# A change to a kernel

A Trainium2 kernel in Tile. Each change is traced through the code before it is run; then its result is given, and at the end why.

## The inputs

From the reference program:

~~~python
D_MODEL = 1024
BATCH = 1
SEQ = 512
DEPTH = 2
DEC_BATCH = 8
DEC_SEQ = 1
PAST_LEN = 4096
PAGE_SIZE = 128
H_A = 4
DK_A = 64
DV_A = 64
W_A = H_A * DV_A
CHUNK_A = 64
MIN_F = 1e-20
H_B = 8
Q_LORA = 384
KV_LORA = 256
NOPE_DIM = 64
ROPE_DIM = 32
V_DIM = 64
W_B = H_B * V_DIM
ROPE_BASE = 10000.0
Q_BLOCK = 128
SM_SCALE = (NOPE_DIM + ROPE_DIM) ** -0.5
MASK_VALUE = -1e30
W_C = 256
G_C = 4
CONV_W = 3
MIX_WIDTH = W_A + W_B + W_C
FFN_HIDDEN = -(-8 * D_MODEL // (3 * 256)) * 256
EPS = 1e-6
A_Q = 0
A_F = A_Q + H_A * DK_A
A_I = A_F + H_A * DK_A
A_G = A_I + W_A
B_Q = A_G + W_A
B_KV = B_Q + Q_LORA
B_R = B_KV + KV_LORA
C_B = B_R + ROPE_DIM
C_C = C_B + W_C
C_H = C_C + W_C
IN_WIDTH = C_H + W_C
kernel_name = 'hymba_hgrn2_mla_shortconv_step'
_drawn_inputs = setup_inputs
def setup_inputs(seed: int = 0) -> dict:
    key = jax.random.key(seed)
    ks = jax.random.split(key, 26)
    n_pages = PAST_LEN // PAGE_SIZE
    n_pool = (5 * DEC_BATCH * n_pages + 3) // 4
    perm = jax.random.permutation(ks[0], n_pool)
    page_table = perm[:DEC_BATCH * n_pages].reshape(DEC_BATCH, n_pages).astype(jnp.int32)
    return {
        'x_prompt': _normal(ks[1], (BATCH, SEQ, D_MODEL), 1.0),
        'x_sample': _normal(ks[2], (DEC_BATCH, DEC_SEQ, D_MODEL), 1.0),
        'cache_kv_latent': _normal(ks[3], (DEPTH, n_pool, PAGE_SIZE, KV_LORA), 1.0),
        'cache_k_rope': _normal(ks[4], (DEPTH, n_pool, PAGE_SIZE, ROPE_DIM), 1.0),
        'state_hgrn': _normal(ks[5], (DEPTH, DEC_BATCH, H_A, DK_A, DV_A), 0.3),
        'state_conv': _normal(ks[6], (DEPTH, DEC_BATCH, CONV_W - 1, W_C), 1.0),
        'page_table': page_table,
        'norm_mix_g': _gain(ks[7], (DEPTH, D_MODEL)),
        'w_in': _normal(ks[8], (DEPTH, D_MODEL, IN_WIDTH), D_MODEL ** -0.5),
        'hgrn_lb': _gain(ks[9], (DEPTH, H_A * DK_A)),
        'hgrn_onorm_g': _gain(ks[10], (DEPTH, DV_A)),
        'mla_q_norm_g': _gain(ks[11], (DEPTH, Q_LORA)),
        'mla_w_q_up': _normal(ks[12], (DEPTH, Q_LORA, H_B, NOPE_DIM + ROPE_DIM), Q_LORA ** -0.5),
        'mla_kv_norm_g': _gain(ks[13], (DEPTH, KV_LORA)),
        'mla_w_kv_up': _normal(ks[14], (DEPTH, KV_LORA, H_B, NOPE_DIM + V_DIM), KV_LORA ** -0.5),
        'mla_q_head_g': _gain(ks[15], (DEPTH, NOPE_DIM + ROPE_DIM)),
        'mla_k_head_g': _gain(ks[16], (DEPTH, NOPE_DIM + ROPE_DIM)),
        'mla_onorm_g': _gain(ks[17], (DEPTH, W_B)),
        'conv_w': _normal(ks[18], (DEPTH, CONV_W, W_C), CONV_W ** -0.5),
        'conv_onorm_g': _gain(ks[19], (DEPTH, W_C)),
        'w_out': _normal(ks[20], (DEPTH, MIX_WIDTH, D_MODEL), MIX_WIDTH ** -0.5),
        'norm_ffn_g': _gain(ks[21], (DEPTH, D_MODEL)),
        'w_gate': _normal(ks[22], (DEPTH, D_MODEL, FFN_HIDDEN), D_MODEL ** -0.5),
        'w_up': _normal(ks[23], (DEPTH, D_MODEL, FFN_HIDDEN), D_MODEL ** -0.5),
        'w_down': _normal(ks[24], (DEPTH, FFN_HIDDEN, D_MODEL), FFN_HIDDEN ** -0.5),
    }
def setup_inputs(seed=0):
    import zlib
    import numpy as np
    out = dict(_drawn_inputs(seed))
    spreads = {}
    factors = {}
    for name, (base, spread) in spreads.items():
        noise = np.random.default_rng([zlib.crc32(name.encode()), seed]).standard_normal(out[name].shape)
        drawn = base * np.exp(spread * noise) if base else spread * noise
        out[name] = __import__('jax').numpy.asarray(drawn.astype(out[name].dtype))
    for name, factor in factors.items():
        out[name] = (out[name] * factor).astype(out[name].dtype)
    return out
~~~

## The kernel

This version passes the check below. Parts that the changes do not touch are left out, as marked.

~~~python
from contextlib import ExitStack
import numpy as np
import concourse.bass as bass
import concourse.tile as tile
from concourse import mybir
F32 = mybir.dt.float32
F32R = mybir.dt.float32r
I32 = mybir.dt.int32
U32 = mybir.dt.uint32
AF = mybir.ActivationFunctionType
ALU = mybir.AluOpType
AX = mybir.AxisListType
PSUM = bass.MemoryType.PSUM
P = 128
D = 1024
L = 2
S = 512
NB = 8
T = S + NB
CH = T // 2
NPG = 32
PG = 128
POOL_N = 320
PAST = NPG * PG
LAT = 256
ROPE = 32
FF = 22
EPS = 1e-6
MIN_F = 1e-20
LN_SPLIT = 2.0 ** -40
SCALE = 96 ** -0.5
NEG = -1e30
Z_F, Z_Q, Z_G, Z_I, Z_CQ, Z_CKV, Z_R, Z_B, Z_C, Z_H = 0, 2, 4, 6, 8, 11, 13, 14, 16, 18
NZ = 20
G_MIX, G_FFN, G_QN, G_KVN, G_QH, G_KN, G_KR, G_BO, G_HO, G_CO, G_CW, G_LB = 0, 8, 16, 19, 21, 23, 24, 25, 29, 30, 32, 38
NG = 42
C_ID, C_ONE, C_SE, C_SO, C_CM, C_SH = [128 * i for i in range(6)]
C_EPS = C_SH + 8 + 64
NC_ = C_EPS + 1
M_ONE, M_B64, M_BQE, M_BQO, M_BR = [128 * i for i in range(5)]
NM = 640
NLEV = 7
HRATE, ARATE = 0.98, 0.96
HSTEP, ASTEP = 3, 5
HOFF = (0, 2, 4, 9, 10)
AOFF = (0, 1, 2, 4, 6, 7, 9)
FILL1 = [1, 1, 1, 1, 1, 1, 0, 1, 1, 0, 1, 1, 1] + [0] * 8 + [0, 1, 0, 1]
FILL2 = [1, 1, 1, 1, 2, 2, 2]
LAST = 8
EARLY = 1
EARLY0 = 0
AH2 = 2
NPOP = 2
NH = 4
TFIRST = 7
PREP = 24
ZSEQ = "s Q e1 v0 v1 G0 v2 v3 G1 z2 e0 H k0 z3 k1 z4 k2 A k3 S z5"
PVW = 2
NNAT = 6
NCT = 3
def constants():
    c = np.zeros((P, NC_), np.float32)
    i = np.arange(P)
    c[:, C_ID:C_ID + P] = np.eye(P)
    c[:, C_ONE:C_ONE + P] = 1.0
    same = (i[:, None] % 32 == i[None, :] % 32).astype(np.float32)
    c[:, C_SE:C_SE + P] = same * (i[:, None] >= 64)
    c[:, C_SO:C_SO + P] = same * (i[:, None] < 64)
    c[:, C_CM:C_CM + P] = np.where(i[None, :] <= i[:, None], 0.0, NEG)
    c[:, C_SH:C_SH + 8] = i[:, None] % 32 == np.arange(8)[None, :]
    c[0:8, C_SH + 8:C_SH + 72] = np.repeat(np.eye(8), 8, axis=1).reshape(8, 64)
    c[:, C_EPS] = EPS
    m = np.zeros((P, NM), np.float32)
    m[:, M_ONE:M_ONE + P] = 1.0
    m[:, M_B64:M_B64 + P] = (i[:, None] // 64 == i[None, :] // 64) / 64.0
    m[0:64, M_BQE:M_BQE + 64] = 1 / 64
    m[64:96, M_BQE + 64:M_BQE + P] = 1 / 32
    m[64:128, M_BQO + 64:M_BQO + P] = 1 / 64
    m[0:32, M_BQO:M_BQO + 64] = 1 / 32
    m[0:32, M_BR:M_BR + P] = 1 / 32
    return c, m
def tables():
    inv = np.power(np.float32(10000.0), -np.arange(16, dtype=np.float32) / np.float32(16))
    pos = np.concatenate([np.arange(S), np.full(NB, PAST)]).astype(np.float32)
    ang = (inv.astype(np.float32)[:, None] * pos[None, :]).astype(np.float32).astype(np.float64)
    cos, sin = np.cos(ang).astype(np.float32), np.sin(ang).astype(np.float32)
    co = np.concatenate([cos, cos])
    si = np.concatenate([-sin, sin])
    one = np.ones((64, T), np.float32)
    return np.concatenate([
        np.concatenate([one, co, si]),
        np.concatenate([co, si, one]),
        np.concatenate([co, si, co, si]),
    ], axis=1)
def level_masks():
    s = np.arange(P)[:, None] % 64
    t = np.arange(64)[None, :]
    out = np.zeros((P, NLEV, 64), np.float32)
    out[:, 0] = s == t
    top = np.floor(np.log2(np.maximum(s ^ t, 1))).astype(int)
    for lev in range(1, NLEV):
        out[:, lev] = (s < t) & (top == lev - 1)
    return out
def layouts(inp):
    a = {k: np.asarray(v) for k, v in inp.items()}
    def kt(w):
        l, r, c = w.shape
        return w.reshape(l, r // P, P, c // P, P).transpose(0, 3, 2, 1, 4).reshape(l, c // P, P, r)
    def col(v):
        return v.reshape(L, -1, P).transpose(0, 2, 1)
    o = {}
    x = np.concatenate([a['x_prompt'].reshape(S, D), a['x_sample'].reshape(NB, D)])
    o['x'] = x.T.reshape(8, P, T).transpose(1, 0, 2)
    w = a['w_in']
    r = w[:, :, 1664:1696]
    rs = np.concatenate([r[:, :, 16:32], r[:, :, 0:16]], axis=2)
    o['w_in'] = kt(np.concatenate([
        w[:, :, 256:512], w[:, :, 0:256], w[:, :, 768:1024], w[:, :, 512:768], w[:, :, 1024:1408], w[:, :, 1408:1664],
        r, rs, r, rs, w[:, :, 1696:2464]], axis=2))
    o['w_out'] = kt(a['w_out'])
    o['w_gate'] = kt(a['w_gate'])
# ... lines 122 to 124 left out
    qn, qr = q[..., 0:64], q[..., 64:96]
    qs = np.concatenate([qr[..., 16:32], qr[..., 0:16]], axis=-1)
    ev = np.concatenate([qn, qr, qs], axis=-1)
    od = np.concatenate([qr, qs, qn], axis=-1)
    q = np.where((np.arange(8) % 2 == 0)[None, None, :, None], ev, od)
    o['w_q_up'] = kt(q.reshape(L, 384, 1024))
    kv = a['mla_w_kv_up']
# ... lines 132 to 141 left out
    def rot(v):
        return np.concatenate([v[:, 64:96], v[:, 80:96], v[:, 64:80]], axis=1)
    g[:, :, G_QH] = np.concatenate([qg[:, 0:64], rot(qg)], axis=1)
    g[:, :, G_QH + 1] = np.concatenate([rot(qg), qg[:, 0:64]], axis=1)
    g[:, :, G_KN] = np.concatenate([kg[:, 0:64], kg[:, 0:64]], axis=1)
    g[:, :, G_KR] = np.concatenate([rot(kg), rot(kg)], axis=1)
    g[:, :, G_BO:G_BO + 4] = col(a['mla_onorm_g'])
    g[:, :, G_HO] = np.concatenate([a['hgrn_onorm_g']] * 2, axis=1)
    g[:, :, G_CO:G_CO + 2] = col(a['conv_onorm_g'])
    g[:, :, G_CW:G_CW + 6] = a['conv_w'].reshape(L, 3, 2, P).transpose(0, 3, 2, 1).reshape(L, P, 6)
    g[:, :, G_LB:G_LB + 4] = a['hgrn_lb'].reshape(L, 2, P).transpose(2, 0, 1).reshape(1, P, 4)
    o['gains'] = g
    o['ct'] = a['cache_kv_latent'].reshape(L, POOL_N, 64, 2, 2, P).transpose(0, 1, 5, 4, 3, 2).reshape(L, POOL_N, P, 2 * PG)
    o['cn'] = a['cache_kv_latent'].reshape(L, POOL_N * 64, 2 * LAT)
    o['krt'] = a['cache_k_rope'].reshape(L, POOL_N, 64, 2, ROPE).transpose(0, 1, 4, 3, 2).reshape(L, POOL_N * ROPE, PG)
    pt = a['page_table'].astype(np.int32)
    o['pages'] = pt.reshape(1, NB * NPG)
    o['pages2'] = np.repeat(pt.reshape(NB * NPG // 2, 2).T, 64, axis=0)
    o['pages4'] = np.repeat(pt.reshape(NB * 8, 4).T, 32, axis=0)
    o['st_h'] = a['state_hgrn'].reshape(L, NB, 2, P, 64).transpose(0, 3, 2, 1, 4)
    o['st_c'] = a['state_conv'].reshape(L, NB, 2, 2, P).transpose(0, 4, 3, 2, 1)
    o['consts'], o['mats'] = constants()
    o['tables'] = tables()
    o['levels'] = level_masks().reshape(P, NLEV * 64)
    i = np.arange(P, dtype=np.float32)
    o['rows'] = np.stack([i % 64, i % 32], axis=1)
    return {k: np.ascontiguousarray(v) for k, v in o.items()}
OUTS = {
    'y': (P, 8, T),
    'ckv': (L, P, 2, T),
    'kr': (L, ROPE, T),
    'hp': (L, P, 2, 64),
    'hs': (L, P, 2, NB, 64),
    'cp': (L, P, 2, 2),
    'cs': (L, P, 2, 2, NB),
}
def returned(r):
    y = r['y'].transpose(1, 0, 2).reshape(D, T).T
    ckv = r['ckv'].transpose(0, 2, 1, 3).reshape(L, LAT, T).transpose(0, 2, 1)
    kr = r['kr'].transpose(0, 2, 1)
    hp = r['hp'].reshape(L, 2, 64, 2, 64).transpose(0, 3, 1, 2, 4).reshape(L, 1, 4, 64, 64)
    hs = r['hs'].reshape(L, 2, 64, 2, NB, 64).transpose(0, 4, 3, 1, 2, 5).reshape(L, NB, 4, 64, 64)
    cp = r['cp'].transpose(0, 3, 2, 1).reshape(L, 1, 2, 256)
    cs = r['cs'].transpose(0, 4, 3, 2, 1).reshape(L, NB, 2, 256)
    c = np.ascontiguousarray
    return (c(y[:S].reshape(1, S, D)), c(y[S:].reshape(NB, 1, D)),
            c(ckv[:, :S].reshape(L, 1, S, LAT)), c(kr[:, :S].reshape(L, 1, S, ROPE)), c(hp), c(cp),
            c(ckv[:, S:].reshape(L, NB, 1, LAT)), c(kr[:, S:].reshape(L, NB, 1, ROPE)), c(hs), c(cs))
class Trunk:
    NT_SLOTS = 68
    NW_SLOTS = 10
    def __init__(self, tc, ctx, a):
        self.tc, self.nc, self.a = tc, tc.nc, a
        self.cp = ctx.enter_context(tc.tile_pool(name="const", bufs=1))
        self.pool = ctx.enter_context(tc.tile_pool(name="work", bufs=1))
        self.pp = ctx.enter_context(tc.tile_pool(name="psum", bufs=8, space=PSUM))
        self.n = 0
    def nm(self, s):
        self.n += 1
        return f"{s}_{self.n}"
    def t(self, name="t", dt=F32):
        return self.pool.tile([P, T], dt, tag="t", bufs=self.NT_SLOTS, name=self.nm(name))
    def w(self, name="w", dt=F32):
        return self.pool.tile([P, 1056], dt, tag="w", bufs=self.NW_SLOTS, name=self.nm(name))
    def s(self, name="s", dt=F32):
        return self.pool.tile([P, 256], dt, tag="s", bufs=16, name=self.nm(name))
    def y(self, name="y", dt=F32):
        return self.pool.tile([P, 64], dt, tag="y", bufs=16, name=self.nm(name))
    def ps(self, name="ps"):
        return self.pp.tile([P, 512], F32, tag="ps", bufs=4, name=self.nm(name))
    def pk(self, name="pk"):
        return self.pp.tile([P, 512], F32, tag="pk", bufs=4, name=self.nm(name))
    def bank2(self):
        return [self.pk("b0"), self.ps("b1")]
    def mm(self, out, lhsT, rhs, start=True, stop=True):
        self.nc.tensor.matmul(out, lhsT, rhs, start=start, stop=stop)
    def tt(self, out, a, b, op, e=None):
        (e or self.nc.vector).tensor_tensor(out=out, in0=a, in1=b, op=op)
    def stt(self, out, a, sc, b, op0=ALU.mult, op1=ALU.mult):
        self.nc.vector.scalar_tensor_tensor(out=out, in0=a, scalar=sc, in1=b, op0=op0, op1=op1)
    def ts(self, out, a, s1, s2=None, op0=ALU.mult, op1=ALU.add, e=None):
        if s2 is None:
            (e or self.nc.vector).tensor_scalar(out=out, in0=a, scalar1=s1, scalar2=None, op0=op0)
        else:
            (e or self.nc.vector).tensor_scalar(out=out, in0=a, scalar1=s1, scalar2=s2, op0=op0, op1=op1)
    def act(self, out, a, f, **k):
        self.nc.scalar.activation(out=out, in_=a, func=f, **k)
    def c(self, col, n=P, p0=0, p1=P):
        return self.consts[p0:p1, col:col + n]
    def g(self, col, p0=0, p1=P):
        return self.gains[p0:p1, col:col + 1]
    def split(self, hi, lo, src, e=None):
        if e is self.nc.scalar or e is None:
            self.act(hi, src, AF.Copy)
        else:
            e.tensor_copy(out=hi, in_=src)
        self.tt(lo, src, hi.bitcast(F32), ALU.subtract)
# ... lines 239 to 255 left out
    def rsqrt(self, srcs, inv, out, n):
        for _ in self.rsqrt_steps(srcs, inv, out, n):
            pass
    def halves(self, sq, e=None, n=T):
        hi, lo = self.t("sh", F32R), self.t("sl", F32R)
        self.act(hi[:, 0:n], sq[:, 0:n], AF.Copy)
        self.tt(lo[:, 0:n], sq[:, 0:n], hi[:, 0:n].bitcast(F32), ALU.subtract, e)
        return hi, lo
    def sums(self, out, mat, sq, c):
        for i, x in enumerate(sq):
            self.mm(out, self.mats[:, mat:mat + P], x[:, c], i == 0, i == 1)
    def stat(self, mat, sq):
        out = []
        for h in range(2):
            b = self.ps("stat") if h and self.spread else self.pk("stat")
            self.sums(b[:, 0:CH], mat, sq, slice(h * CH, (h + 1) * CH))
            out.append((b[:, 0:CH], h * CH, CH))
        return out
# ... lines 274 to 301 left out
    def w_tile(self, n, name, dt=F32):
        return self.t(name, dt) if n <= T else self.w(name, dt)
    def w_dma(self, i):
        if i >= self.limit or i in self.raw or i in self.high or i in self.got:
            return
        ap, n = self.items[i]
        r = self.w_tile(n, "wr")
        self.w_queue.dma_start(out=r[:, 0:n], in_=ap)
        self.raw[i] = r
    def w_hi(self, i):
        if i >= self.limit or i in self.high or i in self.got:
            return
        self.w_dma(i)
        n = self.items[i][1]
        r = self.raw.pop(i)
        hi = self.w_tile(n, "wh", F32R)
        if self.hi_engine is self.nc.scalar:
            self.act(hi[:, 0:n], r[:, 0:n], AF.Copy)
        else:
            self.hi_engine.tensor_copy(out=hi[:, 0:n], in_=r[:, 0:n])
        self.high[i] = (r, hi)
    def w_split(self, i):
        if i >= self.limit or i in self.got:
            return
        self.w_hi(i)
        n = self.items[i][1]
        r, hi = self.high.pop(i)
        lo = self.w_tile(n, "wl", F32R)
        self.tt(lo[:, 0:n], r[:, 0:n], hi[:, 0:n].bitcast(F32), ALU.subtract)
        self.got[i] = (hi, lo)
    def w_get(self, i):
        self.w_split(i)
        got = self.got.pop(i)
        for n in range(1, self.ahead + 1):
            self.w_split(i + n)
        if self.early:
            self.w_hi(i + self.ahead + 1)
        self.w_dma(i + self.ahead + 1 + self.early)
        return got
    def dense(self, wt, acts, k0, nk, banks, total, halves=(0, 1)):
        hi, lo = wt
        for k in range(nk):
            kk = k0 + k
            ah, al = acts[kk]
            wh, wl = hi[:, k * P:(k + 1) * P], lo[:, k * P:(k + 1) * P]
            for n, (wx, ax) in enumerate(((wh, ah), (wh, al), (wl, ah))):
                for h in halves:
                    self.mm(banks[h][:, 0:CH], wx, ax[:, h * CH:(h + 1) * CH],
                            kk == 0 and n == 0, kk == total - 1 and n == 2)
    def run(self):
# ... lines 352 to 354 left out
        self.consts = self.cp.tile([P, NC_], F32, name="consts")
        self.mats = self.cp.tile([P, NM], F32R, name="mats")
        self.idx = self.cp.tile([1, NB * NPG], I32, name="idx")
        self.idx2 = self.cp.tile([P, NB * NPG // 2], I32, name="idx2")
        self.idx4 = self.cp.tile([P, NB * 8], I32, name="idx4")
        rows = self.cp.tile([P, 2], F32, name="rows")
        self.lb = self.cp.tile([P, 8], F32, name="lb")
        self.gains2 = [self.cp.tile([P, NG], F32, name=f"gains{i}") for i in range(L)]
        self.xt = [self.t("x") for _ in range(8)]
        nc.sync.dma_start(out=self.gains2[0], in_=a['gains'][0])
        self.acc = self.rstd = None
# ... lines 366 to 387 left out
    def square_in(self, k, e=None):
        sq = self.t("sq")
        self.act(sq, self.xt[k], AF.Square)
        if self.acc is None:
            self.acc = []
        if len(self.acc) < 2:
            self.acc.append(sq)
        else:
            self.tt(self.acc[k % 2], self.acc[k % 2], sq, ALU.add, e or self.nc.gpsimd)
    def gain_split(self, k, gcol):
        h, lo = self.t("hh", F32R), self.t("hl", F32R)
        self.act(h, self.xt[k], AF.Copy, scale=self.g(gcol + k))
        self.stt(lo, self.xt[k], self.g(gcol + k), h.bitcast(F32), ALU.mult, ALU.subtract)
        return h, lo
    def x_sums(self):
        self.tt(self.acc[0], self.acc[0], self.acc[1], ALU.add)
        self.acc = self.halves(self.acc[0])
    def x_rstd(self):
        r = self.t("rstd")
        if isinstance(self.acc, list):
            self.x_sums()
        st = self.stat(M_ONE, self.acc)
        self.acc = None
        self.rsqrt(st, 1.0 / D, r, T)
        return r
    def layer(self, l):
        nc, a = self.nc, self.a
        self.l = l
        self.gains = self.gains2[l]
        if l == 0:
            nc.sync.dma_start(out=self.xt[0], in_=a['x'][:, 0, :])
            self.w_dma(0)
            for k in range(1, 8):
                nc.sync.dma_start(out=self.xt[k], in_=a['x'][:, k, :])
            self.w_dma(1)
            self.w_dma(2)
            self.w_dma(3)
            nc.sync.dma_start(out=self.consts, in_=a['consts'])
            mats = self.w("mats")
            nc.sync.dma_start(out=mats[:, 0:NM], in_=a['mats'])
            nc.sync.dma_start(out=self.gains2[1], in_=a['gains'][1])
            h = [self.gain_split(0, G_MIX)]
            self.w_split(0)
            h += [self.gain_split(k, G_MIX) for k in range(1, 8)]
            self.w_split(1)
            for k in range(8):
                self.square_in(k, nc.vector if k % 4 == 3 else None)
                if k == 3:
                    self.w_split(2)
            self.x_sums()
            self.act(self.mats, mats[:, 0:NM], AF.Copy)
            del mats
            nc.sync.dma_start(out=self.idx, in_=a['pages'])
            nc.sync.dma_start(out=self.idx2, in_=a['pages2'])
            nc.sync.dma_start(out=self.idx4, in_=a['pages4'])
            nc.sync.dma_start(out=self.rows, in_=a['rows'])
            self.ts(self.idx2, self.idx2, 64.0, self.rows[:, 0:1], e=nc.gpsimd)
            self.ts(self.idx4, self.idx4, float(ROPE), self.rows[:, 1:2], e=nc.gpsimd)
        else:
            nc.scalar.preload_act_table_set("natural_log_exp_and_others")
            h, self.next_h = self.next_h, None
        self.z_phase(h)
        del h
        self.mixers()
        self.ffn()
# ... lines 453 to 467 left out
    def sq_of(self, src):
        q = self.t("sq")
        self.act(q, src, AF.Square)
        return q
    def step(self):
        self.tasks = [g for g in reversed(self.tasks) if next(g, self) is not self][::-1]
    def begin(self, task):
        next(task)
        self.tasks.append(task)
    def presum(self, sqs):
        for q in sqs[1:]:
            self.tt(sqs[0], sqs[0], q, ALU.add, self.nc.gpsimd)
        return self.halves(sqs[0], self.nc.gpsimd)
# ... lines 481 to 493 left out
        self.ckv = []
        kr = self.t("kr")
        self.qT, self.kT = [], [None] * 8
        def q_latent(zq, sq):
            acc = self.presum(sq)
            yield
            rq = self.t("rq")
            for _ in self.rsqrt_steps(self.stat(M_ONE, acc), 1.0 / 384, rq, T):
                pass
            for i in range(3):
                self.stt(zq[i], zq[i], self.g(G_QN + i), rq)
            for i in range(3):
                hi, lo = self.t("cqh", F32R), self.t("cql", F32R)
                self.split(hi, lo, zq[i])
                cq.append((hi, lo))
# ... lines 509 to 540 left out
        def evac(banks):
            dst, sq = self.t("ev"), self.t("sq")
            for i in range(2):
                self.act(dst[:, i * CH:(i + 1) * CH], banks[i][:, 0:CH], AF.Copy)
                self.act(sq[:, i * CH:(i + 1) * CH], banks[i][:, 0:CH], AF.Square)
            return dst, sq
        def q_head(hd, qs, sq):
            sq = self.halves(sq, nc.gpsimd)
            self.tt(qs, qs, tab_o if hd % 2 else tab_e, ALU.mult, nc.gpsimd)
            yield
            r = self.t("rh")
            for _ in self.rsqrt_steps(self.stat(M_BQO if hd % 2 else M_BQE, sq), 1.0, r, T):
                yield
            self.tt(qs, qs, r, ALU.mult)
# ... lines 555 to 613 left out
        def k_project(j):
            banks = self.bank2()
            for kt in range(2):
                o = 528 * kt + 264 * (j // 2) + 128 * (j % 2)
                ws = (self.wkh[:, o:o + P], self.wkl[:, o:o + P])
                for n, (wx, ax) in enumerate(((0, 0), (0, 1), (1, 0))):
                    for i in range(2):
                        self.mm(banks[i][:, 0:CH], ws[wx], ck[kt][ax][:, i * CH:(i + 1) * CH],
                                kt == 0 and n == 0, kt == 1 and n == 2)
            kn, sq = evac(banks)
            self.step()
            self.begin(k_head(j, kn, sq))
        def v_project(i, w):
            b = self.pk("v")
            for kt in range(2):
                for n, (ax, wx) in enumerate(((0, 0), (0, 1), (1, 0))):
                    self.mm(b, ck[kt][ax][:, i * P:(i + 1) * P], w[wx][:, kt * 512:(kt + 1) * 512],
                            kt == 0 and n == 0, kt == 1 and n == 2)
            v = self.t("v")
            self.act(v[:, 0:512], b, AF.Copy)
            self.v.append(v)
        def z_block(e):
            z[e] = self.z_tile(e, h)
            self.step()
# ... lines 638 to 671 left out
    def hgrn_silus(self, z):
        for e in (Z_Q, Z_Q + 1, Z_G, Z_G + 1):
            self.act(z[e], z[e], AF.Silu)
    def hgrn_gates(self, z):
        for j in range(2):
            self.act(z[Z_F + j], z[Z_F + j], AF.Sigmoid)
        self.nc.scalar.preload_act_table_set("natural_log_exp_and_others")
# ... lines 679 to 724 left out
        for gq in range(4):
# ... lines 726 to 747 left out
    def mixers(self):
        self.mixed = [self.t("mix") for _ in range(8)]
        self.spread = False
        self.sn, self.prepared = None, False
        self.levels = self.t("lev")
        self.nc.sync.dma_start(out=self.levels[:, 0:NLEV * 64], in_=self.a['levels'])
        streams = [[self.first_streams(), HRATE, 0.0], [self.attend(), ARATE, 0.0]]
        out = None
        def fill():
            nonlocal out
            if out is None:
                out = self.out_half(0)
            if out is not True and next(out, self) is self:
                out = True
        for n, _ in enumerate(self.samples):
            if n % 2 and n >= TFIRST:
                self.step()
            for x in list(streams):
                x[2] += x[1]
                while x[2] >= 1.0:
                    x[2] -= 1.0
                    if x in streams and next(x[0], self) is self:
                        streams.remove(x)
            if not streams and self.page >= NB * NPG - PREP and not self.prepared:
                fill()
        while streams:
            for x in list(streams):
                if next(x[0], self) is self:
                    streams.remove(x)
        while not self.prepared:
            fill()
        for i, _ in enumerate(self.last):
            for _ in range(FILL1[i] if i < len(FILL1) else 0):
                fill()
        for i, _ in enumerate(self.sample_end()):
            for _ in range(FILL2[i]):
                fill()
        while out is not True:
            fill()
        self.z = self.qT = self.kT = self.v = self.levels = None
        for _ in self.out_half(1):
            pass
        self.acts = self.mixed = None
    @staticmethod
    def slow(steps):
        for _ in steps:
            yield
            yield
    def first_streams(self):
        yield from self.slow(self.conv())
        yield from self.hgrn()
# ... lines 799 to 836 left out
    def transpose4(self, src):
        b = self.ps("tr")
        for i in range(4):
            self.nc.tensor.transpose(b[:, i * P:(i + 1) * P], src[:, i * P:(i + 1) * P], self.c(C_ID))
        return b
    def hgrn(self):
# ... lines 843 to 871 left out
        def views(j, lev):
            n = 1 << (lev - 1)
            return [x[:, 0:S].rearrange("p (m e i) -> p m e i", e=2, i=n)
                    for x in (qks[j, lev], rows[j][0], rows[j][1], rows[j][4])]
        def padded(pad, hh):
            return pad[64 * hh:64 * hh + 64, 0:1024].rearrange("p (c h t) -> p c h t", h=2, t=64)[:, :, hh, :]
        def diffs(j, lev):
            if lev:
                qks[j, lev] = self.t("qk")
                n = 1 << (lev - 1)
                o, _, _, b = views(j, lev)
                ref = b[:, :, 0, n - 1:n].to_broadcast([P, S // (2 * n), n])
                self.tt(o[:, :, 1, :], b[:, :, 1, :], ref, ALU.subtract, pool)
                self.tt(o[:, :, 0, :], ref, b[:, :, 0, :], ALU.subtract, pool)
        def expo(j, lev):
            if lev:
                self.act(qks[j, lev][:, 0:S], qks[j, lev][:, 0:S], AF.Exp)
# ... lines 889 to 937 left out
        for g in gens:
            yield from self.slow(g)
    def hgrn_rest(self, j, k, q, g, vi, b, vt, acc, pad):
        nc, a, l, pool = self.nc, self.a, self.l, self.nc.gpsimd
        for par in range(2):
# ... lines 943 to 1035 left out
        for _ in self.rsqrt_steps(self.stat(M_B64, sq), 1.0, r, T, True):
# ... lines 1037 to 1042 left out
    def attend(self):
# ... lines 1044 to 1047 left out
        def scores(u):
            h, i = u
            b = self.pk("sc")
            self.mm(b[:, 0:P * (i + 1)], self.qT[h][:, i * P:(i + 1) * P], self.kT[h][:, 0:P * (i + 1)])
            if i == 3:
                self.qT[h] = self.kT[h] = None
            st[u] = [b]
        def peak(u):
            h, i = u
            b = st[u][0]
            self.tt(b[:, i * P:(i + 1) * P], b[:, i * P:(i + 1) * P], self.c(C_CM), ALU.add)
            m = self.y("pm")
            nc.vector.reduce_max(out=m[:, 0:1], in_=b[:, 0:P * (i + 1)], axis=AX.X)
            self.ts(m[:, 1:2], m[:, 0:1], -SCALE)
            st[u].append(m)
        def expo(u):
            h, i = u
            b, m = st[u]
            p = self.t("pr")
            self.act(p[:, 0:P * (i + 1)], b[:, 0:P * (i + 1)], AF.Exp, bias=m[:, 1:2], scale=SCALE,
                     accum_out=m[:, 2:3])
            st[u] = [p, m]
        def norm(u):
            h, i = u
            p, m = st[u]
            nc.vector.reciprocal(out=m[:, 3:4], in_=m[:, 2:3])
            self.ts(p[:, 0:P * (i + 1)], p[:, 0:P * (i + 1)], m[:, 3:4])
        def turn(u):
            h, i = u
            p, _ = st[u]
            b = self.ps("pt")
            for k in range(i + 1):
                nc.tensor.transpose(b[:, k * P:(k + 1) * P], p[:, k * P:(k + 1) * P], self.c(C_ID))
            st[u] = [b]
        def copy(u):
            h, i = u
            pt = self.t("pt")
            self.act(pt[:, 0:P * (i + 1)], st[u][0][:, 0:P * (i + 1)], AF.Copy)
            st[u] = [pt]
        def values(u):
            h, i = u
# ... lines 1089 to 1091 left out
            if i == 0:
                banks[j] = self.ps("ov")
            pts = [st.pop((h - 1, i))[0], st.pop((h, i))[0]]
            for k in range(i + 1):
                for hh in range(2):
                    self.mm(banks[j][64 * hh:64 * hh + 64, i * P:(i + 1) * P],
                            self.v[k][:, (2 * j + hh) * 64:(2 * j + hh + 1) * 64], pts[hh][:, k * P:(k + 1) * P],
                            k == 0, k == i)
        def done(j):
            o, r, sq = self.t("bo"), self.t("br"), self.t("sq")
            yield
            self.act(o[:, 0:S], banks[j], AF.Copy)
            self.act(sq[:, 0:S], banks.pop(j), AF.Square)
            yield
            sq = self.halves(sq, nc.gpsimd, S)
# ... lines 1107 to 1117 left out
        for n in range(ASTEP * (len(units) - 1) + AOFF[-1] + 1):
            for f, k in reversed(stages):
                if (n - k) % ASTEP == 0 and 0 <= (n - k) // ASTEP < len(units):
                    m = (n - k) // ASTEP
                    f(units[m])
                    if f is values and m % 8 == 7:
                        ready.append(self.slow(done(m // 8)))
            ready = [g for g in ready if next(g, self) is not self]
            yield
        for g in ready:
            yield from g
    def sample(self):
        nc, a, l = self.nc, self.a, self.l
        self.olat = [self.s("olat"), self.s("olat")]
        for x in self.olat:
            nc.gpsimd.memset(x[:, 64:80], 0.0)
        self.nat = [self.t("nat") for _ in range(NNAT)]
        self.pp2 = [self.w("p"), self.w("p")]
        raw, halves, krs, todo = {}, {}, {}, []
        npair = NB * NPG // 2
        def load(i):
            if i >= npair or i in raw or i in halves:
                return
            r = self.t("ct")
            for pgi in range(2):
                n = 2 * i + pgi
                reg = nc.sync.value_load(self.idx[0:1, n:n + 1], min_val=0, max_val=POOL_N - 1)
                nc.sync.dma_start(out=r[:, pgi * 256:(pgi + 1) * 256],
                                  in_=a['ct'][l][bass.ds(reg, 1)].rearrange("o p c -> (o p) c"))
            raw[i] = r
        def halve(i):
            if i >= npair or i in halves:
                return
            load(i)
            r = raw.pop(i)
            hi, lo = self.t("cth", F32R), self.t("ctl", F32R)
            v = [x[:, 0:512].rearrange("p (k g t) -> p g k t", k=4, g=2) for x in (hi, lo)]
            self.split(v[0], v[1], r[:, 0:512].rearrange("p (g k t) -> p g k t", k=4, g=2))
            halves[i] = (hi, lo)
        def load_kr(b, gqs):
            if b >= NB:
                return
            if b not in krs:
                krs[b] = self.w("kr")
            k = krs[b]
            for gq in gqs:
                nc.gpsimd.indirect_dma_start(
                    out=k[:, gq * P:(gq + 1) * P], out_offset=None, in_=a['krt'].rearrange("l n c -> (l n) c"),
                    in_offset=bass.IndirectOffsetOnAxis(ap=self.idx4[:, 8 * b + gq:8 * b + gq + 1], axis=0),
                    element_offset=l * POOL_N * ROPE * PG)
        def set_q(b):
            if b >= NB:
                return
            q = self.qabs[:, 0:128].rearrange("p (k b h) -> p k b h", k=2, b=8)[:, :, b, :]
            o = 256 + 264 * (b % 2)
            hv = self.wkh.rearrange("p (k c) -> p k c", k=2)[:, :, o:o + 8]
            lv = self.wkl.rearrange("p (k c) -> p k c", k=2)[:, :, o:o + 8]
            self.split(hv, lv, q)
        def nat(b, i):
            if b == NB - 1:
                return self.nat_last[i]
            return self.nat[(b * NPG // 2 + i) % NNAT]
        def load_nat(b, i):
            n = b * NPG // 2 + i
            nc.gpsimd.indirect_dma_start(
                out=nat(b, i)[:, 0:512], out_offset=None, in_=a['cn'].rearrange("l n c -> (l n) c"),
                in_offset=bass.IndirectOffsetOnAxis(ap=self.idx2[:, n:n + 1], axis=0),
                element_offset=l * POOL_N * PG * LAT)
        def chain(b, s1, ss, sr):
            y, u = self.s("cy"), self.s("cu")
            self.ts(ss, ss, 1.0 / 64, EPS)
            if b < NB - 1:
                todo.extend((b, i) for i in range(NNAT - 1))
            yield
            self.act(y, ss, AF.Ln)
            yield
            self.act(y, y, AF.Exp, scale=-0.5)
            self.act(u, y, AF.Square)
            yield
            self.stt(u, u, -0.5, ss)
            self.stt(y, u, 1.5, y, ALU.add, ALU.mult)
            self.tt(s1, s1, y, ALU.mult)
            yield
            self.tt(s1, s1, sr, ALU.add)
            m = self.y("m")
            s1h = s1.rearrange("p (t h) -> p h t", h=8)
            snb = self.sn[:, 8 * b:8 * b + 8]
            nc.vector.reduce_max(out=m[:, 0:8], in_=s1h, axis=AX.X)
            self.tt(m[:, 0:8], m[:, 0:8], snb, ALU.max)
            yield
# ... lines 1208 to 1210 left out
            yield
            nc.vector.reduce_max(out=m[0:8, 8:9], in_=ps[0:8, 0:P], axis=AX.X)
            yield
            yield
            ps = self.ps("mb")
            nc.tensor.transpose(ps[:, 0:8], m[0:8, 8:9].to_broadcast([8, P]), self.consts[0:8, C_ID:C_ID + 8])
            yield
            nc.vector.tensor_copy(out=m[:, 24:32], in_=ps[:, 0:8])
            s1t = s1.rearrange("p (t h) -> p t h", h=8)
            self.tt(s1t, s1t, m[:, 24:32].rearrange("p (o h) -> p o h", o=1).to_broadcast([P, NPG, 8]), ALU.subtract)
            self.tt(m[:, 32:40], snb, m[:, 24:32], ALU.subtract)
            yield
            p = self.pp2[b % 2]
            pv = p[:, 0:1024].rearrange("p (t c) -> p t c", c=32)
            self.act(pv[:, :, 0:8], s1t, AF.Exp, scale=SCALE)
            self.act(m[:, 32:40], m[:, 32:40], AF.Exp, scale=SCALE)
            yield
            nc.vector.tensor_reduce(out=m[:, 40:48], in_=pv[:, :, 0:8].rearrange("p t h -> p h t"), axis=AX.X, op=ALU.add)
            yield
            acc = self.ps("pv")
            for t in range(NPG):
                i = t // 2
                while (b, i) in todo:
                    load_nat(*todo.pop(0))
                gq = t % 4
                self.mm(acc[32 * gq:32 * gq + 32, 0:256], pv[:, t, :], nat(b, i)[:, (t % 2) * 256:(t % 2) * 256 + 256],
                        t < 4, t >= NPG - 4)
                if t % 2 and i + NNAT - 1 < NPG // 2 and b < NB - 1:
                    todo.append((b, i + NNAT - 1))
                if t % 4 == 3:
                    yield
                    if b < NB - 1:
                        for _ in range(PVW):
                            yield
            o = self.s("ol")
            self.act(o, acc[:, 0:256], AF.Copy)
            yield
            yield
            ps = self.ps("ol")
            for kt in range(2):
                self.mm(ps[:, 8 * kt:8 * kt + 8], o[:, kt * P:(kt + 1) * P], self.c(C_SH, 8))
            self.mm(ps[:, 16:24], self.c(C_ONE), m[:, 40:48])
            yield
            pn = m[:, 32:40]
            self.tt(m[:, 40:48], ps[:, 16:24], pn, ALU.add)
            nc.vector.reciprocal(out=m[:, 40:48], in_=m[:, 40:48])
            for kt in range(2):
                self.stt(m[:, 48:56], pn, self.ckv[kt][:, S + b:S + b + 1], ps[:, 8 * kt:8 * kt + 8], ALU.mult, ALU.add)
                self.tt(self.olat[kt][:, 0:64].rearrange("p (h b) -> p h b", b=8)[:, :, b], m[:, 48:56], m[:, 40:48], ALU.mult)
            yield
        for i in range(NCT):
# ... lines 1262 to 1267 left out
        for b in range(NB):
            s1, ss, sr = self.s("s1"), self.s("ss"), self.s("sr")
            w0 = 256 + 8 * (b % 2)
            qo = 256 if b % 2 else 0
            ko = 0 if b % 2 else 8
            for t in range(NPG):
                n = b * NPG + t
                pr = n // 2
                if t % 2 == 0:
                    load(pr + NCT)
                    halve(pr + 1)
                    cur = halves.pop(pr)
                sq = self.t("ksq")
                for hf in range(2):
                    ps = self.pk("k")
                    c0, cn = ((0, 256), (w0, 264))[hf]
                    for kt in range(2):
                        o = (2 * kt + t % 2) * P
                        for i, (cx, wx) in enumerate(((cur[0], self.wkh), (cur[0], self.wkl), (cur[1], self.wkh))):
                            self.mm(ps[:, 0:cn], cx[:, o:o + P], wx[:, 528 * kt + c0:528 * kt + c0 + cn],
                                    kt == 0 and i == 0, kt == 1 and i == 2)
                    k0 = ko if hf else 0
                    self.act(sq[:, 256 * hf:256 * hf + 256], ps[:, k0:k0 + 256], AF.Square)
                    if hf:
                        self.act(s1[:, 8 * t:8 * t + 8], ps[:, qo:qo + 8], AF.Copy)
                nc.vector.tensor_reduce(out=ss[:, 8 * t:8 * t + 8], in_=sq[:, 0:512].rearrange("p (h d) -> p h d", d=64),
                                        axis=AX.X, op=ALU.add)
                if t == 2:
                    set_q(b + 1)
                if b == 0 and t in (6, 8):
                    nc.gpsimd.memset(self.pp2[t == 8][:, 0:1024], 0.0)
                if b == NB - 1 and t == LAST:
                    self.nat_last = [self.t("natl") for _ in range(NPG // 2)]
                    todo.extend((b, i) for i in range(NPG // 2))
                if t == 10:
                    k = krs.pop(b)[:, 0:1024].rearrange("p (x g c) -> p x g c", x=2, g=4)
                    psr = self.ps("sr")
                    for gq in range(4):
                        self.mm(psr[32 * gq:32 * gq + 32, 0:256], self.bd[:, 32 * b:32 * b + 32], k[:, :, gq, :])
                    del k
                    srt = self.t("srt")
                    self.act(srt[:, 0:512].rearrange("p (x h d) -> p x h d", x=4, h=2),
                             psr[:, 0:256].rearrange("p (x h d) -> p x h d", x=4, h=1).to_broadcast([P, 4, 2, 64]), AF.Copy)
                if 14 <= t < 22:
                    load_kr(b + 1, [t - 14])
                if t == 12:
# ... lines 1314 to 1318 left out
                    for hh in range(2):
                        r = slice(64 * hh, 64 * hh + 64)
                        for x in range(2):
                            self.act(dst[r, x], src[r, x, :, :, hh, :], AF.Copy)
                    psr = srt = src = None
                self.page = n
                for _ in range(NPOP):
                    if todo:
                        load_nat(*todo.pop(0))
                chains = [g for g in chains if next(g, self) is not self]
                yield
# ... lines 1330 to 1336 left out
    def sample_end(self):
# ... lines 1338 to 1342 left out
        for kt in range(2):
            for j in range(4):
                self.mm(ps[32 * j:32 * j + 32, 0:P], self.olat[kt][:, 16 * j:16 * j + 32],
                        wv[:, kt * 512 + j * P:kt * 512 + (j + 1) * P], kt == 0, kt == 1)
        yield
        ot = self.s("ot")
        self.act(ot[:, 0:P], ps[:, 0:P], AF.Copy)
        yield
        ps = self.ps("ov")
        nc.tensor.transpose(ps[:, 0:P], ot[:, 0:P], self.c(C_ID))
        yield
        o = self.y("bs")
        pv = ps[:, 0:P].rearrange("p (j h b) -> p j h b", j=4, h=4)
        ov = o[:, 0:32].rearrange("p (j b) -> p j b", j=4)
        for hh in range(2):
            r = slice(64 * hh, 64 * hh + 64)
            nc.vector.tensor_copy(out=ov[r], in_=pv[r, :, hh, :])
        sq = self.y("sq")
        self.act(sq[:, 0:32], o[:, 0:32], AF.Square)
        sq = self.halves(sq, None, 32)
        yield
        b = self.ps("stat")
        self.sums(b[:, 0:32], M_B64, sq, slice(0, 32))
        yield
        r = self.y("rs")
        self.rsqrt([(b[:, 0:32], 0, 32)], 1.0, r[:, 0:32], 32)
        for j in range(4):
            self.stt(self.mixed[2 + j][:, S:T], o[:, 8 * j:8 * j + 8], self.g(G_BO + j), r[:, 8 * j:8 * j + 8])
        self.wkh = self.wkl = self.nat = self.nat_last = self.pp2 = self.ckv = self.olat = None
    def out_half(self, half):
        at = self.at[self.l]['out']
        if half == 0:
            self.ahead = 1
            self.early = EARLY0
            self.limit = at + 16
            self.w_queue = self.nc.scalar
            self.w_dma(at)
            self.w_dma(at + 1)
            self.acts = [(self.t("mh", F32R), self.t("ml", F32R)) for _ in range(8)]
            self.h2 = []
            for k in (6, 7, 0, 1, 2, 3, 4, 5):
                c = slice(0, S if 2 <= k < 6 else T)
                self.split(self.acts[k][0][:, c], self.acts[k][1][:, c], self.mixed[k][:, c])
                yield
                if k == 0:
                    self.w_split(at)
                    self.w_dma(at + 2)
                if k == 4:
                    self.w_split(at + 1)
            self.prepared = True
            yield
        else:
            self.ahead = AH2
            self.w_queue = self.nc.sync
            self.early = 1
            self.limit = self.at[self.l + 1]['out'] if self.l + 1 < L else len(self.items)
            for k in range(2, 6):
                self.split(self.acts[k][0][:, S:T], self.acts[k][1][:, S:T], self.mixed[k][:, S:T])
        c = slice(half * CH, (half + 1) * CH)
        for e in range(8):
            b = self.ps("wo")
            wt = self.w_get(at + 8 * half + e)
            if half:
                self.dense(wt, self.acts, 0, 8, {half: b}, 8, (half,))
            else:
                for k0, nk in ((0, 3), (3, 3), (6, 2)):
                    self.dense([x[:, k0 * P:(k0 + nk) * P] for x in wt], self.acts, k0, nk, {half: b}, 8, (half,))
                    if k0 < 6:
                        yield
            del wt
            if half and e:
                self.h2.append(self.gain_split(e - 1, G_FFN))
            self.tt(self.xt[e][:, c], self.xt[e][:, c], b[:, 0:CH], ALU.add)
            if half:
                self.square_in(e)
            yield
        if half:
            self.h2.append(self.gain_split(7, G_FFN))
    def residual(self, e, banks):
        x = self.xt[e]
        for i in range(2):
            c = slice(i * CH, (i + 1) * CH)
            self.tt(x[:, c], x[:, c], banks[i][:, 0:CH], ALU.add)
        self.square_in(e)
    def ffn(self):
# ... lines 1428 to 1430 left out
        def gate(bg, bu):
            gt, ut = self.t("gt"), self.t("ut")
            for i in range(2):
                c = slice(i * CH, (i + 1) * CH)
                self.tt(gt[:, c], bg[i][:, 0:CH], rstd[:, c], ALU.mult)
                self.tt(ut[:, c], bu[i][:, 0:CH], rstd[:, c], ALU.mult)
            self.act(gt, gt, AF.Silu)
            self.tt(gt, gt, ut, ALU.mult, self.nc.gpsimd)
            hi, lo = self.t("fh", F32R), self.t("fl", F32R)
            self.split(hi, lo, gt)
            ff.append((hi, lo))
# ... lines 1442 to 1452 left out
        def ahead(n):
            if self.l + 1 < L:
                while len(self.next_h) < n:
                    self.gains = self.gains2[self.l + 1]
                    self.next_h.append(self.gain_split(len(self.next_h), G_MIX))
# ... lines 1458 to 1469 left out
def build(nc, tc, a):
    with ExitStack() as ctx:
        ctx.enter_context(tc.manual_schedule())
        Trunk(tc, ctx, a).run()
def kernel(**inputs):
# ... lines 1475 to 1478 left out
    a = {n: nc.dram_tensor(f"in_{n}", v.shape, mybir.dt.from_np(v.dtype), kind="ExternalInput").ap()
         for n, v in arrays.items()}
    for n, shape in OUTS.items():
        a[n] = nc.dram_tensor(f"out_{n}", shape, F32, kind="ExternalOutput").ap()
# ... lines 1483 to 1487 left out
~~~

## The check

Each version is built for the chip and then run in the instruction-level simulator with its race detector on. The run must end, and the outputs must be finite and agree with the reference within bounds. A version can fail by a data race, a semaphore race, a deadlock, NaN or inf, wrong values, a read of memory that it has not written, or a refusal by the build. The simulator fills memory that was never written with NaN and refuses most reads of bytes that still belong to an earlier tile. Tile gives a tile its slot at its first write; tiles of one tag take their slots in the order in which the code first writes them, while other ready work may be reordered; a deadlock over slots is found when the kernel is built.

## Change 1, to the kernel above

~~~diff
--- before.py
+++ after.py
@@ -56,7 +56,9 @@
 PREP = 24
 ZSEQ = "s Q e1 v0 v1 G0 v2 v3 G1 z2 e0 H k0 z3 k1 z4 k2 A k3 S z5"
 PVW = 2
-NNAT = 6
+NLO = (0, 1)
+NHE = 1
+NNAT = 5
 NCT = 3
 def constants():
     c = np.zeros((P, NC_), np.float32)
@@ -67,7 +69,7 @@
     c[:, C_SE:C_SE + P] = same * (i[:, None] >= 64)
     c[:, C_SO:C_SO + P] = same * (i[:, None] < 64)
     c[:, C_CM:C_CM + P] = np.where(i[None, :] <= i[:, None], 0.0, NEG)
-    c[:, C_SH:C_SH + 8] = i[:, None] % 32 == np.arange(8)[None, :]
+    c[:, C_SH:C_SH + 8] = (i[:, None] % 8 == np.arange(8)[None, :]) & (i[:, None] % 32 < 16)
     c[0:8, C_SH + 8:C_SH + 72] = np.repeat(np.eye(8), 8, axis=1).reshape(8, 64)
     c[:, C_EPS] = EPS
     m = np.zeros((P, NM), np.float32)
@@ -1131,8 +1133,8 @@
         self.olat = [self.s("olat"), self.s("olat")]
         for x in self.olat:
             nc.gpsimd.memset(x[:, 64:80], 0.0)
-        self.nat = [self.t("nat") for _ in range(NNAT)]
-        self.pp2 = [self.w("p"), self.w("p")]
+        nats, nsplit = {}, {}
+        self.pp2 = [self.w("p", F32R), self.w("p", F32R)]
         raw, halves, krs, todo = {}, {}, {}, []
         npair = NB * NPG // 2
         def load(i):
@@ -1173,16 +1175,26 @@
             hv = self.wkh.rearrange("p (k c) -> p k c", k=2)[:, :, o:o + 8]
             lv = self.wkl.rearrange("p (k c) -> p k c", k=2)[:, :, o:o + 8]
             self.split(hv, lv, q)
-        def nat(b, i):
-            if b == NB - 1:
-                return self.nat_last[i]
-            return self.nat[(b * NPG // 2 + i) % NNAT]
         def load_nat(b, i):
             n = b * NPG // 2 + i
+            nats[b, i] = self.t("nat")
             nc.gpsimd.indirect_dma_start(
-                out=nat(b, i)[:, 0:512], out_offset=None, in_=a['cn'].rearrange("l n c -> (l n) c"),
+                out=nats[b, i][:, 0:512], out_offset=None, in_=a['cn'].rearrange("l n c -> (l n) c"),
                 in_offset=bass.IndirectOffsetOnAxis(ap=self.idx2[:, n:n + 1], axis=0),
                 element_offset=l * POOL_N * PG * LAT)
+        def split_nat(b, i):
+            while (b, i) in todo:
+                load_nat(*todo.pop(0))
+            r = nats.pop((b, i))
+            hi, lo = self.t("nh", F32R), self.t("nl", F32R)
+            if NHE:
+                self.act(hi[:, 0:512], r[:, 0:512], AF.Copy)
+            else:
+                nc.vector.tensor_copy(out=hi[:, 0:512], in_=r[:, 0:512])
+            self.tt(lo[:, 0:512], r[:, 0:512], hi[:, 0:512].bitcast(F32), ALU.subtract, nc.gpsimd if i % NLO[1] < NLO[0] else None)
+            nsplit[b, i] = (hi, lo)
+            if i + NNAT - 1 < NPG // 2 and b < NB - 1:
+                todo.append((b, i + NNAT - 1))
         def chain(b, s1, ss, sr):
             y, u = self.s("cy"), self.s("cu")
             self.ts(ss, ss, 1.0 / 64, EPS)
@@ -1222,26 +1234,38 @@
             yield
             p = self.pp2[b % 2]
             pv = p[:, 0:1024].rearrange("p (t c) -> p t c", c=32)
-            self.act(pv[:, :, 0:8], s1t, AF.Exp, scale=SCALE)
+            pf = self.s("pf")
+            pf3 = pf.rearrange("p (t h) -> p t h", h=8)
+            self.act(pf3, s1t, AF.Exp, scale=SCALE)
             self.act(m[:, 32:40], m[:, 32:40], AF.Exp, scale=SCALE)
             yield
-            nc.vector.tensor_reduce(out=m[:, 40:48], in_=pv[:, :, 0:8].rearrange("p t h -> p h t"), axis=AX.X, op=ALU.add)
+            nc.vector.tensor_reduce(out=m[:, 40:48], in_=pf3.rearrange("p t h -> p h t"), axis=AX.X, op=ALU.add)
+            self.act(pv[:, :, 0:8], pf3, AF.Copy)
+            yield
+            self.tt(pv[:, :, 8:16], pf3, pv[:, :, 0:8].bitcast(F32), ALU.subtract)
+            del pf, pf3
+            split_nat(b, 0)
+            yield
+            split_nat(b, 1)
             yield
             acc = self.ps("pv")
-            for t in range(NPG):
-                i = t // 2
-                while (b, i) in todo:
-                    load_nat(*todo.pop(0))
-                gq = t % 4
-                self.mm(acc[32 * gq:32 * gq + 32, 0:256], pv[:, t, :], nat(b, i)[:, (t % 2) * 256:(t % 2) * 256 + 256],
-                        t < 4, t >= NPG - 4)
-                if t % 2 and i + NNAT - 1 < NPG // 2 and b < NB - 1:
-                    todo.append((b, i + NNAT - 1))
-                if t % 4 == 3:
-                    yield
-                    if b < NB - 1:
-                        for _ in range(PVW):
-                            yield
+            for qd in range(NPG // 4):
+                if b == NB - 1 and qd < NPG // 4 - 1:
+                    split_nat(b, 2 * qd + 2)
+                    split_nat(b, 2 * qd + 3)
+                parts = [nsplit.pop((b, 2 * qd + x)) for x in range(2)]
+                for x in range(2):
+                    for gq in range(4):
+                        self.mm(acc[32 * gq:32 * gq + 32, 0:256], pv[:, 4 * qd + gq, :],
+                                parts[gq // 2][x][:, (gq % 2) * 256:(gq % 2) * 256 + 256],
+                                qd == 0 and x == 0, qd == NPG // 4 - 1 and x == 1)
+                del parts
+                yield
+                if b < NB - 1:
+                    for x in range(PVW):
+                        if x < 2 and qd < NPG // 4 - 1:
+                            split_nat(b, 2 * qd + 2 + x)
+                        yield
             o = self.s("ol")
             self.act(o, acc[:, 0:256], AF.Copy)
             yield
@@ -1297,7 +1321,6 @@
                 if b == 0 and t in (6, 8):
                     nc.gpsimd.memset(self.pp2[t == 8][:, 0:1024], 0.0)
                 if b == NB - 1 and t == LAST:
-                    self.nat_last = [self.t("natl") for _ in range(NPG // 2)]
                     todo.extend((b, i) for i in range(NPG // 2))
                 if t == 10:
                     k = krs.pop(b)[:, 0:1024].rearrange("p (x g c) -> p x g c", x=2, g=4)
@@ -1368,7 +1391,7 @@
         self.rsqrt([(b[:, 0:32], 0, 32)], 1.0, r[:, 0:32], 32)
         for j in range(4):
             self.stt(self.mixed[2 + j][:, S:T], o[:, 8 * j:8 * j + 8], self.g(G_BO + j), r[:, 8 * j:8 * j + 8])
-        self.wkh = self.wkl = self.nat = self.nat_last = self.pp2 = self.ckv = self.olat = None
+        self.wkh = self.wkl = self.pp2 = self.ckv = self.olat = None
     def out_half(self, half):
         at = self.at[self.l]['out']
         if half == 0:
~~~

### Trace

1. Hunks in order.
- Constants: `NNAT` 6 → 5; new `NLO = (0, 1)`, `NHE = 1`.
- `C_SH`: selector becomes `(i % 8 == h) & (i % 32 < 16)`, shape [128, 8].
- `sample` head: the `self.nat` ring goes; `self.pp2` becomes two `F32R` tiles of tag "w", [128, 1056].
- `load_nat` takes a fresh tag "t" tile per pair; new `split_nat` makes `hi`, `lo` (`F32R`, tag "t").
- `chain`: Exp goes to a new `pf` (tag "s", [128, 256]); `pv[:, :, 0:8]` and `pv[:, :, 8:16]` hold its two parts; the loop runs over `qd` 0..7 with `F32R` operands into `acc[32*gq:32*gq+32, 0:256]` (tag "ps").
- `nat_last` and its clean-up are removed. The memset of `self.pp2` stays, now on an `F32R` tile. No explicit semaphore is touched.

2. Arithmetic. `pv[:, t, :]` is [128, 32]: columns 0:8 hi, 8:16 lo, 16:32 zero from the memset of `[:, 0:1024]` at `b == 0`, `t` 6 and 8. Output rows 32gq+0..7 receive p_hi·(V_hi + V_lo), rows 32gq+8..15 receive p_lo·(V_hi + V_lo), the rest zero. The selector for h = 3 picks rows 3, 11, 35, 43, 67, 75, 99, 107, which adds both parts over four quadrants. Does another reader of `C_SH` columns 0:8 see the changed rows 8..15? The only printed reader is `self.c(C_SH, 8)` in `chain`; `own_scores` and `sample_queries` are left out.

3. Page indices. Old: page t uses pair t//2, columns (t%2)*256, quadrant t%4. New: t = 4qd+gq, pair 2qd + gq//2, columns (gq%2)*256. For qd 0, gq 3: t 3, pair 1, columns 256:512. For qd 4, gq 1: t 17, pair 8, columns 256:512. For qd 7, gq 2: t 30, pair 15, columns 0:256. All three match the old map.

4. PSUM bits. `start` is true only at `qd == 0 and x == 0`, once for each `gq`. The Trainium skill, "PSUM — Partial Sum Buffer", states that a first matmul clears the bits of its bank only on the quadrants it writes, so four groups in four quadrants of one bank are independent. Each quadrant gets 16 matmuls, the first overwriting. `self.act(o, acc[:, 0:256], AF.Copy)` reads all 128 partitions, each written.

5. The `todo` queue for b < 7. Chain start queues pairs 0..3. `split_nat(b, i)` queues i+4 while i+4 < 16: split 0 queues 4, split 11 queues 15, split 12 queues nothing. Each split of i first drains `todo` up to (b, i), so `nats.pop((b, i))` finds its tile. Splits 0 and 1 come before the loop; after qd 0 come 2 and 3; after qd 6 come 14 and 15; after qd 7 none. `nsplit.pop` at qd q needs 2q and 2q+1, both made one trip earlier. For b = 7 all 16 pairs are queued at `t == LAST`, and splits 2q+2, 2q+3 come at the head of trips 0..6. Every pair is loaded, split and popped once.

6. Written bytes. The indirect DMA writes `[:, 0:512]`; `hi` and `lo` are written and read on 0:512 only. `NLO` gives `i % 1 < 0`, false, so the subtract runs on VectorE with both inputs at partition 0. `pf3` is [128, 32, 8] = 256 columns, fully written by the Exp before the reduce, the copy and the subtract. In `self.tt(pv[:, :, 8:16], pf3, pv[:, :, 0:8].bitcast(F32), ...)` output and input columns are disjoint. On ScalarE the added Copy follows two Exp instructions; Tile orders it against `pf`.

7. Reuse of `pp2[b % 2]`. The new yields lengthen a chain by three steps; the loop keeps 8 × 3 = 24 steps, as before (1 + `PVW` per four pages). About 15 steps before, 5 from Exp to loop, 24 in the loop and 4 after give under 50 steps, with chains starting 32 steps apart. Chain b+2 writes the same tile 64 steps after chain b did; chain b's last matmul is traced about 29 steps after its write. The rewrite follows the last read in trace order.

8. Slots. Tag "t", 68 slots: before, 6 ring tiles live throughout and 16 more for b = 7, so 22 at the peak. After: for b < 7 about 4 raw and up to 4 split tiles (two pairs) plus 2 to 4 in flight; for b = 7 up to 16 raw plus chain 6's 8 to 12, or later 14 raw with 4 to 8 split tiles. The peak is about 22 to 26, near the old one. Tag "s", 16 slots, gains `pf` for three steps. The full count of live tiles depends on `hgrn`, `attend` and `out_half` overlap, partly left out, so a slot deadlock can be neither shown nor excluded. Pool sizes in bytes are unchanged.

9. Operand legality. Every printed `F32R` matmul (`dense`, `sums`, `k_project`, `v_project`, the `ps[:, 0:cn]` key matmul) has a 128-column stationary operand and writes all 128 partitions from partition 0. Every printed matmul into a partition slice had plain `F32` operands: the old `pv` loop, `values`, the `psr` matmul on `k`. The new line is `self.mm(acc[32 * gq:32 * gq + 32, 0:256], pv[:, 4 * qd + gq, :], parts[...])` with both operands `F32R`, M = 32, start partition 0, 32, 64, 96. Is a column tile legal for float32r? The Trainium skill, "TensorE: Matmul & The Clock Gate", states that the output's start partition is the column tile, carried by the `col_grp` mask, and that the back end refuses a tile position that differs from the operands' start partitions. The Trainium skill, "PSUM — Partial Sum Buffer", notes in its zero-region measurements that float32r matmuls force `col_grp` to 0xf, all four column groups. For gq 0 the output starts at the lowest quadrant of 0xf, which agrees. For gq 1 at qd 0, x 0 the output starts at partition 32 and needs column group 1 alone, which a forced 0xf cannot express. The same conflict holds for gq 2 and 3, in every chain and both layers.

10. The memset. `nc.gpsimd.memset(self.pp2[t == 8][:, 0:1024], 0.0)` now writes a float32r tile with no bitcast; the printed float32r writers are activations, copies and subtracts. The Trainium skill does not say whether a GpSimd memset may write that dtype. It is traced before the first chain's matmul, and a refusal would fall in the same class.

11. Weighing. Indices, accumulation flags, written bytes and the `pp2` reuse close. First in rank is the float32r matmul into `acc[32:64, 0:256]`: it is independent of schedule and is met when the kernel is built. The skill states the forced mask in passing, not the refusal itself, so some doubt remains. Second is the float32r memset, also a build matter. Third is a possible slot deadlock on tag "t" at b = 7, not shown by the printed lines. The forecast is a refusal by the build.

Verdict before the run: the build refuses it (chance of passing: 27 in 100).

### Result

The version was refused by the build.

~~~text
AssertionError: memset: ap has dtype dt.float32r, which MEMSET cannot write (the compiler back end fails NEFF generation with NCC_IXCG864, an ISA check); memset a float32 bitcast of the access pattern instead, ap.bitcast(dt.float32), which fills it with the constant's float32 bits (a float32r matmul truncates the low 12 mantissa bits of whatever the tile holds)
  line 371, in run: self.layer(l)
  line 453, in layer: self.mixers()
  line 764, in mixers: for n, _ in enumerate(self.samples):
  line 1322, in sample: nc.gpsimd.memset(self.pp2[t == 8][:, 0:1024], 0.0)
~~~

## Trying a fix

Step 10 named this fault as a doubt: the change made both `self.pp2` tiles `F32R`, and the kept memset of `[:, 0:1024]` (line 1322) writes float32r, which MEMSET cannot. The repair is the float32 bitcast the message asks for; the `olat` memset is already `F32`.

~~~diff
--- before.py
+++ after.py
@@ -1320,5 +1320,5 @@
                     set_q(b + 1)
                 if b == 0 and t in (6, 8):
-                    nc.gpsimd.memset(self.pp2[t == 8][:, 0:1024], 0.0)
+                    nc.gpsimd.memset(self.pp2[t == 8][:, 0:1024].bitcast(F32), 0.0)
                 if b == NB - 1 and t == LAST:
                     todo.extend((b, i) for i in range(NPG // 2))
~~~

Both dtypes are 4 bytes wide, so the bitcast fills the same 1024 columns with zero bits, which float32r truncation leaves zero; columns 16:32 of each block stay zero for the matmuls. No tile or slot is added. The build stopped before any chain matmul, so step 9's doubt about a float32r output starting at partitions 32, 64 and 96 is untested and may now show, as may a slot deadlock on tag "t". Chance of passing: 46 in 100.

The patched version was refused by the build.

~~~text
DOES NOT COMPILE: (Matmult: I-4263)Source Kernel "kernel:"File "kernel.py",line 219 [INTERNAL_ERROR] [NCC_IXCG864] ISA check failed
 6# 0x0000561A8C68259B in bin/walrus_driver
[cut]
~~~

### A second try, on top of the first

The first fault is gone: the memset passes, and the fault it hid shows, the one step 9 put first. The back end's ISA check refuses a `Matmult` made at line 219, which is `mm`; the message is cut and names no operand. The new `F32R` calls of `mm` that differ in kind are those into `acc[32 * gq:32 * gq + 32, 0:256]`: M = 32, starting at partitions 0, 32, 64, 96, with column groups forced to all four. These are the likely ones. A repair must give full-width outputs from partition 0. With 16 columns a page, the window `p[:, 16 * t:16 * t + 128]` puts page t's parts in rows 0 to 15 always; later pages fall in rows 16 to 127. All pages then form one accumulation group, and the selector matmul must read only the first quadrant.

~~~diff
--- before.py
+++ after.py
@@ -1234,5 +1234,5 @@
             yield
             p = self.pp2[b % 2]
-            pv = p[:, 0:1024].rearrange("p (t c) -> p t c", c=32)
+            pv = p[:, 0:512].rearrange("p (t c) -> p t c", c=16)
             pf = self.s("pf")
             pf3 = pf.rearrange("p (t h) -> p t h", h=8)
@@ -1257,7 +1257,8 @@
                 for x in range(2):
                     for gq in range(4):
-                        self.mm(acc[32 * gq:32 * gq + 32, 0:256], pv[:, 4 * qd + gq, :],
+                        o = 16 * (4 * qd + gq)
+                        self.mm(acc[:, 0:256], p[:, o:o + P],
                                 parts[gq // 2][x][:, (gq % 2) * 256:(gq % 2) * 256 + 256],
-                                qd == 0 and x == 0, qd == NPG // 4 - 1 and x == 1)
+                                qd == 0 and x == 0 and gq == 0, qd == NPG // 4 - 1 and x == 1 and gq == 3)
                 del parts
                 yield
@@ -1273,5 +1274,5 @@
             ps = self.ps("ol")
             for kt in range(2):
-                self.mm(ps[:, 8 * kt:8 * kt + 8], o[:, kt * P:(kt + 1) * P], self.c(C_SH, 8))
+                self.mm(ps[:, 8 * kt:8 * kt + 8], o[0:32, kt * P:(kt + 1) * P], self.c(C_SH, 8, 0, 32))
             self.mm(ps[:, 16:24], self.c(C_ONE), m[:, 40:48])
             yield
~~~

Every float32r matmul of the chain now has 128 stationary columns and writes 128 partitions, as `dense` does. The last window ends at 496 + 128 = 624, inside the 1024 zeroed columns. One start and one stop frame 64 matmuls; rows 16 to 31 are finite and meet selector zeros, and later rows are not read. Slot counts stay those of the change. Chance of passing: 70 in 100.

The patched version passed the check.

The patched version passed, so the build accepts full-width float32r outputs and no slot deadlock remains; it was not run on a chip. The patch cures the fault and gives up the four quadrants: all pages share one accumulation. The hunks ran only together. "A repair must give full-width outputs" is unproven: 32 columns at partition 0 alone was not tried. Step 9 raised this fault; it was step 11 that put it first. "later rows are not read" holds for the selector; the Copy into `o` reads them.

## Why change 1 failed

Two rules decide the case. The first comes from the message: MEMSET cannot write a float32r access pattern, and a float32 bitcast of it is accepted. The default dtype `F32` of `self.w` protected the kept memset before the change. No chain had reached its `pv` matmuls when it was refused, since `chain` needs `ss` from all 32 pages.

The second is borne out by the runs: the back end refused at least one of the float32r matmuls into 32-partition slices of `acc`, and accepts those with 128 output partitions from partition 0. The message names no operand, so the runs show neither which of the four start partitions it refuses nor whether the width alone would be refused. The skill's remark that float32r forces all four column groups agrees with it. Before the change the `pv` operands were plain `F32`.

The build refuses this version, so no program exists and nothing reaches a chip.

The trace in hindsight. The build met the faults in the other order than the trace ranked them. Step 10 named the first line and noted that it "is traced before the first chain's matmul", but left its legality open. Step 11 is false in that "First in rank is the float32r matmul": the memset at `b == 0`, `t == 6` is met first. Step 9's `col_grp` conflict was an inference from a passing remark in the skill; the second refusal and the patched version bear out that at least one of these matmuls is refused, but not that the forced mask is the reason, nor which start partitions are refused. Its list of printed matmuls into a partition slice is incomplete: it omits the one in `sample_end`, whose `wv` is made in left-out lines, and `self.bd` of the `psr` matmul is also made there, so their dtypes are not shown. Step 8 left the slot deadlock open; the patched version keeps the change's tiles and passed, which excludes it there. Its peak of 22 to 26 is added wrongly: its own terms, 16 raw tiles and chain 6's 8 to 12, give 24 to 28. Step 7 miscounts: the yields between the Exp and the loop go from two to four, so the chain grows by two steps, not three, the loop starts 4 steps after the Exp, not 5, and the last matmul is traced 24 steps after the first write of `pv`, not about 29; its conclusion on the reuse of `pp2` is unaffected. Its "About 15 steps before" is too many as well: ten yields are printed before that Exp, and the three left-out lines among them must also make and write `ps`. The page map in step 3 and the 16 matmuls per quadrant in step 4 recount correctly.

To carry over. When a change retypes a tile to `F32R`, check every writer and every matmul of that tile, unchanged lines included: a memset on a float32r access pattern is refused, and so was at least one float32r matmul into a 32-partition slice here. Rank build refusals by the order in which the build meets them.
